# A change to a kernel

A Trainium2 kernel in Tile. Each change is traced through the code before it is run; then its result is given, and at the end why.

## The inputs

From the reference program:

~~~python
D_MODEL = 1024
BATCH = 1
SEQ = 512
DEPTH = 2
N_MIXERS = 2
N_S5_LAYERS = (DEPTH + 1) // 2
N_ATTN_LAYERS = DEPTH // 2
S5_GROUP = 16
S5_GROUPS = D_MODEL // S5_GROUP
S5_STATE = 64
S5_DT_MIN = 1e-3
S5_DT_MAX = 1e-1
S5_EIG_CLIP = -1e-4
ATTN_HEAD_DIM = 64
ATTN_HEADS = D_MODEL // (2 * ATTN_HEAD_DIM)
Q_BLOCK = 128
REL_BUCKETS = 32
REL_MAX_DIST = 128
D_FF = 2816
CONV_WIDTH = 3
NORM_EPS = 1e-6
SUBLN_EPS = 1e-5
kernel_name = "hybrid_s5_diffattn_convffn_encoder"
_drawn_inputs = setup_inputs
def setup_inputs(seed: int = 0) -> dict:
    key = jax.random.key(seed)
    ks = jax.random.split(key, 32)
    nA, nB = N_S5_LAYERS, N_ATTN_LAYERS
    G, P, C = S5_GROUPS, S5_STATE, S5_GROUP
    D, F, dh = D_MODEL, D_FF, ATTN_HEAD_DIM
    nrm = jax.random.normal
    f32 = jnp.float32
    lam_im_base = jnp.pi * jnp.arange(P, dtype=f32)
    return {
        "x": nrm(ks[0], (BATCH, SEQ, D), f32),
        "rel_bias": 0.5 * nrm(ks[1], (REL_BUCKETS, ATTN_HEADS), f32),
        "norm_mix_g": 1.0 + 0.02 * nrm(ks[2], (DEPTH, D), f32),
        "norm_ffn_g": 1.0 + 0.02 * nrm(ks[3], (DEPTH, D), f32),
        "final_norm_g": 1.0 + 0.02 * nrm(ks[4], (D,), f32),
        "s5_lambda_re": -0.5 + 0.01 * nrm(ks[5], (nA, 2, G, P), f32),
        "s5_lambda_im": lam_im_base + 0.01 * nrm(ks[6], (nA, 2, G, P), f32),
        "s5_log_step": jax.random.uniform(ks[7], (nA, 2, G), f32,
                                          minval=math.log(S5_DT_MIN), maxval=math.log(S5_DT_MAX)),
        "s5_b_re": nrm(ks[8], (nA, 2, G, P, C), f32) * (0.5 / C) ** 0.5,
        "s5_b_im": nrm(ks[9], (nA, 2, G, P, C), f32) * (0.5 / C) ** 0.5,
        "s5_c_re": nrm(ks[10], (nA, 2, G, C, P), f32) * (0.5 / P) ** 0.5,
        "s5_c_im": nrm(ks[11], (nA, 2, G, C, P), f32) * (0.5 / P) ** 0.5,
        "s5_d": nrm(ks[12], (nA, D), f32),
        "s5_glu_w": nrm(ks[13], (nA, D, D), f32) * D ** -0.5,
        "s5_glu_b": 0.01 * nrm(ks[14], (nA, D), f32),
        "attn_w_qkv": nrm(ks[15], (nB, D, 3 * D), f32) * D ** -0.5,
        "attn_lambda_q1": 0.1 * nrm(ks[16], (nB, dh), f32),
        "attn_lambda_k1": 0.1 * nrm(ks[17], (nB, dh), f32),
        "attn_lambda_q2": 0.1 * nrm(ks[18], (nB, dh), f32),
        "attn_lambda_k2": 0.1 * nrm(ks[19], (nB, dh), f32),
        "attn_subln_g": 1.0 + 0.02 * nrm(ks[20], (nB, 2 * dh), f32),
        "attn_w_o": nrm(ks[21], (nB, D, D), f32) * D ** -0.5,
        "ffn_w_up": nrm(ks[22], (DEPTH, D, 2 * F), f32) * D ** -0.5,
        "ffn_conv_w": nrm(ks[23], (DEPTH, CONV_WIDTH, 2 * F), f32) * CONV_WIDTH ** -0.5,
        "ffn_conv_b": 0.01 * nrm(ks[24], (DEPTH, 2 * F), f32),
        "ffn_w_down": nrm(ks[25], (DEPTH, F, D), f32) * F ** -0.5,
    }
def setup_inputs(seed=0):
    import zlib
    import numpy as np
    out = dict(_drawn_inputs(seed))
    spreads = {}
    factors = {'norm_ffn_g': 2.976,
     'final_norm_g': 24.284,
     's5_lambda_re': 200.0,
     's5_glu_b': 8.0,
     'attn_subln_g': 84.306,
     'ffn_conv_b': 4.931,
     's5_lambda_im': 24.32,
     's5_log_step': 25.515,
     's5_b_re': 33.728,
     's5_b_im': 33.56,
     's5_c_re': 33.704,
     's5_c_im': 33.4}
    for name, (base, spread) in spreads.items():
        noise = np.random.default_rng([zlib.crc32(name.encode()), seed]).standard_normal(out[name].shape)
        drawn = base * np.exp(spread * noise) if base else spread * noise
        out[name] = __import__('jax').numpy.asarray(drawn.astype(out[name].dtype))
    for name, factor in factors.items():
        out[name] = (out[name] * factor).astype(out[name].dtype)
    return out
~~~

## The kernel

This version passes the check below. Parts that the changes do not touch are left out, as marked.

~~~python
import math
from contextlib import ExitStack
import numpy as np
import concourse.bass as bass
import concourse.tile as tile
from concourse import mybir
from concourse._compat import with_exitstack
F32 = mybir.dt.float32
F32R = mybir.dt.float32r
I32 = mybir.dt.int32
AF = mybir.ActivationFunctionType
ALU = mybir.AluOpType
AX = mybir.AxisListType
PSUM = bass.MemoryType.PSUM
D = 1024
T = 512
NF = 22
# ... lines 18 to 27 left out
C_GLUB, C_MIX1, C_FFN0, C_FFN1, C_FIN, C_CW, C_CB, C_SUB = 0, 8, 16, 24, 32, 40, 304, 392
NVEC = 393
DBG = None
@with_exitstack
def trunk(ctx, tc, xs, xt, sp, bx, cx, sv, vec, lamv, biasw, wglu, wup, wdn, wv, wqk, wo, out):
    nc = tc.nc
    V, S, G, PE, SY = nc.vector, nc.scalar, nc.gpsimd, nc.tensor, nc.sync
    def pool(name, bufs, side=None, space=None):
        kw = dict(name=name, bufs=bufs, reuse_waits="tile")
        if side:
            kw["side"] = side
        if space:
            kw["space"] = space
        return tc.alloc_tile_pool(**kw)
    ctx.enter_context(tc.manual_schedule())
    const = pool("const", 1, "left")
    hup = pool("hup", 1, "left")
    ap_ = pool("arena", 4, "left")
    def arena(dt, shape, name):
        return ap_.tile(shape, dt, tag="A", name=name)
    u = hup.tile([128, 64, 64], F32, tag="hu", name="u")
    s5c = pool("s5c", 1, "left")
# ... lines 50 to 53 left out
    vect = const.tile([128, NVEC], F32, name="vect")
    izp = pool("iz", 1, "left")
    IZ = izp.tile([128, 64, 2, 2, 32], F32, name="IZ")
    syp = pool("syp", 4, "left")
# ... lines 58 to 62 left out
    bxt = arena(F32, [128, 2, 2048], "bxt")
    SY.dma_start(out=spt, in_=sp)
    SY.dma_start(out=svt, in_=sv)
    for i in range(4):
        SY.dma_start(out=u[:, 16 * i:16 * i + 16], in_=xs[:, 1024 * i:1024 * i + 1024])
    SY.dma_start(out=bxt, in_=bx)
    SY.dma_start(out=cxt, in_=cx)
    SY.dma_start(out=vect, in_=vec)
# ... lines 71 to 74 left out
    ident = svt[:, 224:352]
    ones = const.tile([128, 1], F32, name="ones")
    V.memset(ones, 1.0)
    units = [(wglu[i], 2048) for i in range(4)]
    def ffn_units(l):
        us = [(wup[l, j], 2048) for j in range(12)]
        us += [(wdn[l, m], 1408) for m in range(8)]
        us += [(wup[l, j], 2048) for j in range(12, 22)]
        us += [(wdn[l, 8 + m], 1408) for m in range(8)]
        return us
    units += ffn_units(0)
    units += [(wv[i], 1024) for i in range(8)]
    units += [(wqk[h // 2, h % 2], 1024) for h in range(16)]
    units += [(wo[i], 2048) for i in range(4)]
    units += ffn_units(1)
    class WStream:
        def __init__(self):
            self.raw, self.hl, self.nd, self.ns, self.cur = {}, {}, 0, 0, -1
        def dma(self):
            i = self.nd
            if i < len(units):
                src, n = units[i]
                r = self.rawp.tile([128, 2048], F32, tag="raw", name=f"raw{i}")
# ... lines 98 to 130 stand in the diff
        live = list(gens)
        while live:
            for g in list(live):
                try:
                    next(g)
                except StopIteration:
                    live.remove(g)
    ps1 = pool("ps1", 1, space=PSUM)
    sq = arena(F32, [128, 4096], "sq")
    tsc = arena(F32, [128, 4096], "tsc")
    uf = u.rearrange("p g j -> p (g j)")
    nxt = [0]
    def tmp(n=64):
        o = nxt[0]
        nxt[0] += n
        assert nxt[0] <= 4096
        return tsc[:, o:o + n]
    ssp = ps1.tile([128, 512], F32, tag="k", name="ssp", bufs=2)
    for i in range(4):
        S.activation(sq[:, 1024 * i:1024 * i + 1024], uf[:, 1024 * i:1024 * i + 1024], AF.Square)
    for i in range(8):
        PE.matmul(ssp, lhsT=bd, rhs=sq[:, 512 * i:512 * i + 512], start=(i == 0), stop=(i == 7))
    def gain(g0, g1):
        for gi in range(g0, g1):
            S.activation(u[:, gi], u[:, gi], AF.Copy, scale=gnu[:, gi:gi + 1])
    lre, lim, lst = spt[:, 0], spt[:, 1], spt[:, 2]
    def vexp(dst, z):
        n, r, p = tmp(), tmp(), tmp()
        V.tensor_scalar(z, z, -87.0, 88.0, op0=ALU.max, op1=ALU.min)
        yield
        V.tensor_scalar(n, z, LOG2E, MAGIC, op0=ALU.mult, op1=ALU.add)
        yield
        V.tensor_scalar(n, n, MAGIC, None, op0=ALU.subtract)
        yield
        V.scalar_tensor_tensor(r, n, -LN2_HI, z, op0=ALU.mult, op1=ALU.add)
        yield
        V.scalar_tensor_tensor(r, n, -LN2_LO, r, op0=ALU.mult, op1=ALU.add)
        yield
        V.tensor_scalar(p, r, EXP_C[7], None, op0=ALU.mult)
        yield
        for k in range(6, 0, -1):
            V.scalar_tensor_tensor(p, p, EXP_C[k], r, op0=ALU.add, op1=ALU.mult)
            yield
        V.tensor_scalar(r.bitcast(I32), n, 127.0, 8388608.0, op0=ALU.add, op1=ALU.mult)
        yield
        V.scalar_tensor_tensor(dst, p, 1.0, r, op0=ALU.add, op1=ALU.mult)
        yield
    step, mag, ang, nn, rr, sh, cs, sn, zz = (tmp() for _ in range(9))
    nr, den, q1, q2, q3, q4 = (tmp() for _ in range(6))
    def ch_den():
        V.tensor_scalar(lre, lre, -1e-4, None, op0=ALU.min)
        yield
        V.tensor_tensor(q1, lre, lre, op=ALU.mult)
        yield
        V.tensor_tensor(q2, lim, lim, op=ALU.mult)
        yield
        V.tensor_tensor(den, q1, q2, op=ALU.add)
# ... lines 188 to 190 left out
    def ch_ang():
        V.tensor_tensor(ang, step, lim, op=ALU.mult)
        yield
        V.tensor_scalar(nn, ang, 1.0 / (2 * math.pi), MAGIC, op0=ALU.mult, op1=ALU.add)
        yield
        V.tensor_scalar(nn, nn, MAGIC, None, op0=ALU.subtract)
        yield
        V.scalar_tensor_tensor(rr, nn, -TWO_PI_1, ang, op0=ALU.mult, op1=ALU.add)
        yield
        V.scalar_tensor_tensor(rr, nn, -TWO_PI_2, rr, op0=ALU.mult, op1=ALU.add)
        yield
        V.scalar_tensor_tensor(rr, nn, -TWO_PI_3, rr, op0=ALU.mult, op1=ALU.add)
        yield
        V.tensor_scalar(rr, rr, PI_CLAMP, -PI_CLAMP, op0=ALU.min, op1=ALU.max)
        S.activation(sh, rr, AF.Sin, scale=0.5)
        S.activation(sn, rr, AF.Sin)
# ... lines 207 to 210 left out
        V.tensor_tensor(cs, sh, sh, op=ALU.mult)
        yield
        V.tensor_scalar(cs, cs, -2.0, 1.0, op0=ALU.mult, op1=ALU.add)
        yield
    def ch_mag():
        V.tensor_tensor(zz, step, lre, op=ALU.mult)
# ... lines 217 to 223 left out
    FRh = tmp(512).rearrange("p (k d) -> p k d", d=64)
    FIh = tmp(512).rearrange("p (k d) -> p k d", d=64)
    V.tensor_tensor(PRh[:, 1], mag, cs, op=ALU.mult)
    V.tensor_tensor(PIh[:, 1], mag, sn, op=ALU.mult)
    mbuf = [tmp(256) for i in range(4)] + [tmp(64) for i in range(4)]
    def cmul(orr, oi, ar, ai, br, bi, n, alt=0):
# ... lines 230 to 232 left out
        V.tensor_tensor(v[0], ar, br, op=ALU.mult)
        yield
        V.tensor_tensor(v[1], ai, bi, op=ALU.mult)
        yield
        V.tensor_tensor(v[2], ar, bi, op=ALU.mult)
        yield
        V.tensor_tensor(v[3], ai, br, op=ALU.mult)
        yield
        V.tensor_tensor(orr, v[0], v[1], op=ALU.subtract)
        yield
        V.tensor_tensor(oi, v[2], v[3], op=ALU.add)
        yield
    def pk(k, n=1):
        if n == 1:
            return PRh[:, k], PIh[:, k]
        return [x[:, k:k + 1].to_broadcast([128, n, 64]) for x in (PRh, PIh)]
    def ch_f():
        V.tensor_scalar(nr, PRh[:, 1], -1.0, None, op0=ALU.add)
# ... lines 251 to 253 left out
        V.tensor_tensor(q1, nr, lre, op=ALU.mult)
# ... lines 255 to 257 left out
        V.tensor_tensor(q2, nr, lim, op=ALU.mult)
        yield
        V.tensor_tensor(q1, q1, q3, op=ALU.add)
        yield
        V.tensor_tensor(q4, q4, q2, op=ALU.subtract)
# ... lines 263 to 275 left out
    def ftab(g4):
        f = F[g4] = ps1.tile([128, 2, 2, 8, 16], F32, tag="F", name="F", bufs=2)
        for dr in range(2):
            for ti, tab in enumerate((FRh, FIh)):
                src = tab[64 * dr:64 * dr + 64, :, g4 * 16:g4 * 16 + 16]
                if dr == 0:
                    src = src[:, ::-1]
                for ri in range(2):
                    dst = f[64 * ri:64 * ri + 64, dr, ti]
                    sg = 1.0 if ri + ti == 0 else -1.0
                    if g4 == 0 and dr == 1:
                        V.tensor_scalar(dst, src, sg, None, op0=ALU.mult)
                    else:
                        S.mul(dst, src, sg)
# ... lines 290 to 293 left out
    def tok():
        ss, ms, rt = tmp(), tmp(), tmp()
        V.tensor_reduce(ss, ssp.rearrange("p (g j) -> p j g", j=64), axis=AX.X, op=ALU.add)
        V.tensor_scalar(ms, ss, 1.0 / D, 1e-6, op0=ALU.mult, op1=ALU.add)
        rsqrt(rst, ms, rt)
    def unorm(c):
        ub = u[:, 8 * c:8 * c + 8]
        G.tensor_tensor(ub, ub, rst.unsqueeze(1).to_broadcast([128, 8, 64]), op=ALU.mult)
    ddg = vs.tile([128, 16, 16], F32, name="ddg")
    G.tensor_tensor(
        ddg, dq.unsqueeze(2).to_broadcast([128, 16, 16]), dmask.unsqueeze(1).to_broadcast([128, 16, 16]), op=ALU.mult
# ... lines 305 to 309 left out
    def bc(x, d0):
        return x[:, d0:d0 + 8].unsqueeze(2).to_broadcast([128, 8, 8, 16])
    def kbc(tab):
        return tab.rearrange("p k d -> p d k").unsqueeze(3).to_broadcast([128, 8, 8, 16])
# ... lines 314 to 317 left out
    def wbuild():
        for b4 in range(4):
            wt = arena(F32, [128, 2, 16, 8, 16], f"W{b4}")
            W.append(wt)
            for hf in range(2):
                for dr in range(2):
                    d0 = dr * 64 + (2 * b4 + hf) * 8
                    dst = wt[:, dr, hf * 8:hf * 8 + 8]
# ... lines 326 to 361 left out
    for b in range(18):
        p2, dr = divmod(b, 2)
        if b < 16:
            d0 = dr * 64 + p2 * 8
            f = F[p2 // 2]
            fl = (p2 % 2) * 8
# ... lines 368 to 385 left out
        if b < 16:
# ... lines 387 to 399 left out
            if dr == 1:
                kq = vs.tile([128, 2, 2, 128], F32, tag="kq", name="kq", bufs=2)
                S.copy(kq, kps)
# ... lines 403 to 410 left out
            for _ in range(4):
                next(fgen, None)
        if b % 2 == 0 and b >= 2:
            kq = kqs[b // 2 - 1]
            V.tensor_tensor(kq[:, 0, :, 112:128], kq[:, 0, :, 112:128], kq[:, 1, :, 0:16], op=ALU.add)
            V.tensor_tensor(kq[:, 0, :, 112:128], kq[:, 0, :, 112:128], ddg[:, b - 2:b], op=ALU.add)
        if b % 2 == 1 and b >= 3:
            kt(b // 2 - 1, kqs.pop(b // 2 - 1))
        if b == 1:
            chains(cmul(*pk(3), *pk(1), *pk(2), 1), cmul(*pk(5), *pk(1), *pk(4), 1, alt=1))
            chains(cmul(PRh[:, 6:9], PIh[:, 6:9], PRh[:, 2:5], PIh[:, 2:5], *pk(4, 3), 3))
            for dr in range(2):
                for ri in range(2):
                    for tab, src in ((PR, PRh), (PI, PIh)):
                        G.tensor_scalar(tab[64 * ri:64 * ri + 64, :, 64 * dr:64 * dr + 64], src[64 * dr:64 * dr + 64, 1:9],
                                        -1.0 if tab is PI and ri == 0 else 1.0, None, op0=ALU.mult)
            for e in range(2):
                for dr in range(2):
                    rows = slice(64 * dr, 64 * dr + 64)
                    av, iv = (x[rows, 8].rearrange("p (r e) -> p r e", e=2)[:, :, e] for x in (PRh, PIh))
                    for c0, src, sg in ((32 * dr, av, 1.0), (64 + 64 * dr, iv, 1.0), (96 + 64 * dr, iv, -1.0)):
                        G.tensor_scalar(sct[64 * e:64 * e + 64, c0:c0 + 32], src, sg, None, op0=ALU.mult)
    for _ in wgen:
# ... lines 434 to 436 left out
    tp = pool("tp", 1, "left")
    TT = tp.tile([128, 8, 64, 16], F32, name="TT")
    for t in range(8):
        SY.dma_start(out=TT[0:16 * (t + 1), t], in_=KF[16 * (7 - t):128])
        if t < 7:
            SY.dma_start(out=TT[16 * (t + 1):128, t], in_=KB[16:16 * (8 - t)])
    ps2 = pool("ps2", 1, space=PSUM)
    yb = {}
    scp = ps2.tile([128, 512], F32, tag="scp", name="scp", bufs=1)
    S.copy(scp[:, 0:192], sct)
    ARt = scp[:, 0:64].rearrange("p (d r) -> p d r", d=2)
    AIt = scp[:, 64:192].rearrange("p (d i r) -> p d i r", d=2, i=2)
    acc = [ps2.tile([128, 2, 32], F32, tag=f"acc{i}", name=f"acc{i}", bufs=1) for i in range(2)]
    def intra(bk):
        yp = ps2.tile([128, 4, 8, 16], F32, tag="yp", name="yp", bufs=5)
        yb[bk] = yp
        for pl in range(4):
            for e in range(2):
                gi = (bk * 4 + pl) * 2 + e
                PE.matmul(yp[64 * e:64 * e + 64, pl], lhsT=u[:, gi], rhs=TT[:, :, gi], start=(pl == 0), stop=False,
                          skip_group_check=True)
    NB = 5
    ys = [s5c.tile([128, 4, 8, 16], F32, name=f"ys{i}") for i in range(8 - NB)]
    for bk in range(NB, 8):
        intra(bk)
        S.copy(ys[bk - NB], yb.pop(bk))
# ... lines 463 to 467 left out
    def out_half(bk, half, dr):
        yp = yb[bk]
        j0 = 32 * half
        for pl in range(4):
            pr = bk * 4 + pl
            for e in range(2):
                gl = (pr % 8) * 2 + e
                r0 = 64 * e + j0
                PE.matmul(yp[r0:r0 + 32, pl], lhsT=IZ[:, j0:j0 + 32, dr, e, pr], rhs=W[pr // 8][:, dr, gl],
                          start=False, stop=True, skip_group_check=True, tile_position=(0, r0))
    for s in range(64):
        sl = s % 8
        cur = St[:, sl]
        if s < 63:
            if sl == 7:
                Sn = syp.tile([128, 8, 2, 2, 32], F32, tag="yy", name="St")
                nx = Sn[:, 0]
            else:
                Sn = St
                nx = St[:, sl + 1]
            for dr in range(2):
                V.tensor_tensor(acc[dr], cur[:, dr], ARt[:, dr].unsqueeze(1).to_broadcast([128, 2, 32]), op=ALU.mult)
                V.tensor_tensor(scr0[:, dr], cur[:, dr, ::-1], AIt[:, dr], op=ALU.mult)
            for dr in range(2):
                V.tensor_tensor(acc[dr], acc[dr], scr0[:, dr], op=ALU.add)
            for dr in range(2):
                j = s if dr == 0 else 63 - s
                V.tensor_tensor(nx[:, dr], acc[dr], IZ[:, j, dr], op=ALU.add)
        if sl == 7:
            b8 = s - 7
            for dr in range(2):
                for e in range(2):
                    for ri in range(2):
                        src = St[64 * e:64 * e + 64, :, dr, ri]
                        if dr == 0:
                            dst = IZ[64 * ri:64 * ri + 64, b8:b8 + 8, dr, e]
                        else:
                            dst = IZ[64 * ri:64 * ri + 64, 56 - b8:64 - b8, dr, e]
                            src = src[:, ::-1]
                        S.copy(dst, src)
# ... lines 508 to 513 left out
    ws.rawp = pool("raw", 2, "right")
    ws.whl = pool("whl", 2, "right")
    ws.dma()
    ws.dma()
    gx = [None, None]
    def ghl(m):
        i = (m % 4) * 2 + m // 4
        t = gx[i // 4]
        return t[:, i % 4, 0], t[:, i % 4, 1]
    Yt = {}
    def out_fin(bk):
        if bk >= NB:
            yb[bk] = ps2.tile([128, 4, 8, 16], F32, tag="yp", name="yp", bufs=5)
            for pl in range(4):
                pr = bk * 4 + pl
                for dr in range(2):
                    for e in range(2):
                        PE.matmul(yb[bk][64 * e:64 * e + 64, pl], lhsT=IZ[:, :, dr, e, pr],
                                  rhs=W[pr // 8][:, dr, (pr % 8) * 2 + e], start=(pl + dr == 0), stop=True,
                                  skip_group_check=True)
# ... lines 534 to 538 left out
        Y = Yt[bk // 2]
        dst = Y[:, :, (bk % 2) * 4:(bk % 2) * 4 + 4]
        src = yb.pop(bk).rearrange("p r t c -> p t r c")
        if bk >= NB:
            V.tensor_tensor(dst, src, ys[bk - NB].rearrange("p r t c -> p t r c"), op=ALU.add)
        elif bk % 2 == 0:
            S.copy(dst, src)
        else:
            V.tensor_copy(dst, src)
    def gelu(blk):
        Y = Yt.pop(blk)
        if blk % 2 == 0:
            gx[blk // 2] = arena(F32R, [128, 4, 2, 512], f"gx{blk}")
        for e in range(2):
            tr = ps2.tile([128, 64, 8], F32, tag="yp", name="tr", bufs=5)
            for t in range(8):
                PE.transpose(tr[:, :, t], Y[64 * e:64 * e + 64, t].rearrange("p r c -> p (r c)"),
                             ident[64 * e:64 * e + 64, 64 * e:64 * e + 64])
            gt = syp.tile([128, 512], F32, tag="yy", name="gt")
            S.activation(gt, tr.rearrange("p j t -> p (j t)"), AF.Gelu_apprx_tanh)
            ghi, glo = ghl(e * 4 + blk)
            S.activation(ghi, gt, AF.Copy)
            V.tensor_tensor(glo, gt, ghi.bitcast(F32), op=ALU.subtract)
    for blk in range(4):
# ... lines 563 to 565 left out
            gelu(blk - 1)
        if blk == 1:
            ws.split(0)
            ws.split(1)
    gelu(3)
    h = hup.tile([128, 8, 512], F32, tag="hu", name="h")
    for i in range(2):
        SY.dma_start(out=h[:, 4 * i:4 * i + 4], in_=xt[:, 2048 * i:2048 * i + 2048].rearrange("p (m t) -> p m t", t=512))
    ps2.release()
    syp.release()
    izp.release()
    s5c.release()
    xnp = pool("xnp", 1, "left")
    wk = pool("wk", 1, "left")
    xhi = xnp.tile([128, 8, 512], F32R, name="xhi")
    xlo = xnp.tile([128, 8, 512], F32R, name="xlo")
    psd = [None]
    def mm3(ps, wh, wl, xh, xl, first, last):
        PE.matmul(ps, lhsT=wh, rhs=xh, start=first, stop=False)
# ... lines 585 to 616 stand in the diff
    gl = pool("glu", 1, "left")
    lamt = gl.tile([128, 4, 64], F32, name="lamt")
    S.dma_start(out=lamt, in_=lamv)
    lt = gl.tile([128, 2, 64], F32, name="lt")
    lsum = gl.tile([128, 4], F32, name="lsum")
    for i in range(2):
        V.tensor_tensor(lt[:, i], lamt[:, 2 * i], lamt[:, 2 * i + 1], op=ALU.mult)
        V.tensor_reduce(lsum[:, i:i + 1], lt[:, i], axis=AX.X, op=ALU.add)
    S.activation(lsum[:, 2:4], lsum[:, 0:2], AF.Exp)
    nlam = const.tile([128, 1], F32, name="nlam")
    V.tensor_tensor(nlam, lsum[:, 3:4], lsum[:, 2:3], op=ALU.subtract)
    V.tensor_scalar(nlam, nlam, -LAMBDA_INIT, None, op0=ALU.add)
    gsub = const.tile([128, 1], F32, name="gsub")
    V.tensor_scalar(gsub, vect[:, C_SUB:C_SUB + 1], 1.0 - LAMBDA_INIT, None, op0=ALU.mult)
# ... lines 631 to 641 stand in the diff
                o = (ml * 8 + k) * 128
# ... lines 643 to 658 stand in the diff
            G.memset(t[:, 0:514:513], 0.0)
# ... lines 660 to 734 stand in the diff
            ws.split(1)
            for kl in range(2):
                k = un * 2 + kl
                for q in range(4):
                    xh, xl = xhi[:, k, 128 * q:128 * q + 128], xlo[:, k, 128 * q:128 * q + 128]
                    wk_h, wk_l = wh[:, kl * 512:kl * 512 + 512], wl[:, kl * 512:kl * 512 + 512]
                    PE.matmul(vps[q], lhsT=xh, rhs=wk_h, start=(k == 0), stop=False)
                    PE.matmul(vps[q], lhsT=xh, rhs=wk_l, start=False, stop=False)
                    PE.matmul(vps[q], lhsT=xl, rhs=wk_h, start=False, stop=(k == 7))
            if eh == 0 and un == 1:
                rtok = rstd_stat(ssum[0], D, 1e-6)
                rtk = const.tile([128, 4], F32, name="rtk")
                V.tensor_copy(rtk, rtok)
            if eh == 0 and un == 2:
                rbt = rstd_bcast(rtk, D)
        for q in range(4):
            hi, lo = vsl[eh][:, q, 0], vsl[eh][:, q, 1]
# ... lines 752 to 778 stand in the diff
    wop = {}
    def owt(hf, m):
# ... lines 781 to 787 stand in the diff
    def osum(hf, m, ps, ks):
        wh, wl = owt(hf, m)
        for k in ks:
            o = ((m % 4) * 4 + k) * 128
            mm3(ps, wh[:, o:o + 128], wl[:, o:o + 128], ot[hf][:, k, 0], ot[hf][:, k, 1], k == 0, k == 3)
    def oadd(hf, m, ps, first=False):
        V.tensor_tensor(h[:, m], ps, h[:, m], op=ALU.add)
        if hf == 1:
            norm_part(m, C_FFN1, first)
    def ofull(hf, m):
        def f():
            ps = bank("pj", "po")
            osum(hf, m, ps, range(4))
            oadd(hf, m, ps)
        return f
    sc, mxs, pds, biases = {}, {}, {}, {}
    def load_bias(hd):
        biases[hd] = at.tile([128, 896], F32, tag="bias", name="bias", bufs=2)
        SY.dma_start(out=biases[hd], in_=biasw[hd])
    def scores(i):
        hd, q = divmod(i, 4)
        t = qk[hd]
        mx = mxs[i] = at.tile([128, 8], F32, tag="mx", name="mx", bufs=4)
        pss = [bank("sc", "sc") for _ in range(2)]
        for n, (a, b) in enumerate(((0, 2), (0, 3), (1, 2))):
            for c in range(2):
                r = slice(64 * c, 64 * c + 64)
                PE.matmul(pss[c], lhsT=t[r, a, 128 * q:128 * q + 128], rhs=t[r, b], start=(n == 0), stop=(n == 2))
        sc[i] = []
        for c in range(2):
            s = at.tile([128, 512], F32, tag=f"s{c}", name="s", bufs=3 - c)
            V.tensor_tensor_reduce(s, pss[c], biases[hd][:, 384 - 128 * q:896 - 128 * q], op0=ALU.add, op1=ALU.max,
# ... lines 820 to 832 stand in the diff
        pds[i] = s0
    ptt = arena(F32R, [128, 4, 2, 512], "pt")
    def transp(i):
        pd = pds.pop(i)
        q = i % 4
        ps = bank("tr", "ptp").rearrange("p (k t) -> p k t", t=128)
        for kt in range(4):
            PE.transpose(ps[:, kt], pd[:, 128 * kt:128 * kt + 128], ident)
        hi, lo = ptt[:, :, 0, 128 * q:128 * q + 128], ptt[:, :, 1, 128 * q:128 * q + 128]
        S.activation(hi, ps, AF.Copy)
        return lambda: V.tensor_tensor(lo, ps, hi.bitcast(F32), op=ALU.subtract)
    pvs = {}
    def pv(hd):
        ps = bank("pv", "pvp")
        for kt in range(4):
# ... lines 848 to 872 stand in the diff
    fill += [ofull(0, m) for m in range(8)]
    fill = fill[::-1]
    def fl(n=1):
# ... lines 876 to 948 stand in the diff
    xnp.release()
    ws.whl.release()
    ws.rawp.release()
    ap_.release()
    hup.release()
    const.release()
def _buckets():
    rel = np.arange(-511, 512)
    n = np.abs(rel)
    nf = np.maximum(n, 1).astype(np.float32)
    large = 8 + (np.log(nf / np.float32(8)) / np.float32(math.log(128 / 8)) * np.float32(8)).astype(np.int32)
    large = np.minimum(large, 15)
    return np.where(rel > 0, 16, 0) + np.where(n < 8, n, large)
def _layout(i):
    f = np.ascontiguousarray
    a = {k: np.asarray(v) for k, v in i.items()}
    x = a["x"][0]
    r = {}
# ... lines 967 to 998 left out
    vec[:, C_MIX1:C_MIX1 + 8] = cols(a["norm_mix_g"][1])
    vec[:, C_FFN0:C_FFN0 + 8] = cols(a["norm_ffn_g"][0])
    vec[:, C_FFN1:C_FFN1 + 8] = cols(a["norm_ffn_g"][1])
    vec[:, C_FIN:C_FIN + 8] = cols(a["final_norm_g"])
    vec[:, C_CW:C_CW + 264] = cols(a["ffn_conv_w"])
    vec[:, C_CB:C_CB + 88] = cols(a["ffn_conv_b"])
# ... lines 1005 to 1013 left out
    w = a["ffn_w_up"].reshape(2, 8, 128, 2, NF, 128)
    r["wup"] = f(w.transpose(0, 4, 2, 3, 1, 5).reshape(2, NF, 128, 2048))
# ... lines 1016 to 1026 left out
def kernel(**inputs):
# ... lines 1028 to 1037 left out
    return np.ascontiguousarray(y.reshape(128, 8, 512).transpose(2, 1, 0).reshape(1, T, D))
~~~

## The check

Each version is built for the chip and then run in the instruction-level simulator with its race detector on. The run must end, and the outputs must be finite and agree with the reference within bounds. A version can fail by a data race, a semaphore race, a deadlock, NaN or inf, wrong values, a read of memory that it has not written, or a refusal by the build. The simulator fills memory that was never written with NaN and refuses most reads of bytes that still belong to an earlier tile. Tile gives a tile its slot at its first write; tiles of one tag take their slots in the order in which the code first writes them, while other ready work may be reordered; a deadlock over slots is found when the kernel is built. The race detector takes semaphore waits and drains, with what follows from them, as order. Queue order serves between TensorE's matmuls and transposes, except in the row-tile case below; on another engine it does not order a compute instruction's write after an earlier compute instruction's read, whatever the distance. It also counts as data races, when nothing orders them, two engines on one PSUM bank and 32-partition quadrant, reads included; two matmuls from different row tiles of one tiling mode into one bank and quadrant; and two Pool instructions in which different Q7 cores both read or both write the same 16 partitions, the cores being counted from each operand's start partition. A wait on an engine's compute instruction covers its earlier compute instructions. Most reads of SBUF or PSUM bytes last written under another tensor's name are refused, padding included.

## Change 1, to the kernel above

~~~diff
--- before.py
+++ after.py
@@ -98,33 +98,40 @@
                 SY.dma_start(out=r[:, 0:n], in_=src)
                 self.raw[i] = r
                 self.nd += 1
-        def split(self, half):
+        def split(self, half, parts="hl"):
             i = self.ns
             if i >= len(units):
                 return
             n = units[i][1]
-            if half == 0:
+            if half == 0 and "h" in parts:
                 self.hl[i] = (
                     self.whl.tile([128, 2048], F32R, tag="hi", name=f"hi{i}"),
                     self.whl.tile([128, 2048], F32R, tag="lo", name=f"lo{i}"),
                 )
             h0, h1 = (0, n // 256 * 128) if half == 0 else (n // 256 * 128, n)
             hi, lo = self.hl[i]
-            S.activation(hi[:, h0:h1], self.raw[i][:, h0:h1], AF.Copy)
-            V.tensor_tensor(lo[:, h0:h1], self.raw[i][:, h0:h1], hi[:, h0:h1].bitcast(F32), op=ALU.subtract)
-            if half == 1:
-                del self.raw[i]
-                self.ns += 1
+            if "h" in parts:
+                S.activation(hi[:, h0:h1], self.raw[i][:, h0:h1], AF.Copy)
+            if "l" in parts:
+                V.tensor_tensor(lo[:, h0:h1], self.raw[i][:, h0:h1], hi[:, h0:h1].bitcast(F32), op=ALU.subtract)
+                if half == 1:
+                    del self.raw[i]
+                    self.ns += 1
         def start(self):
             self.cur += 1
             while self.nd < min(self.cur + 3, len(units)):
                 self.dma()
             return self.hl.pop(self.cur)
     ws = WStream()
-    def rsqrt(dst, src, tmp, iters=3):
+    def rsqrt(dst, src, tmp, iters=3, V=V):
         V.tensor_scalar(dst.bitcast(I32), src.bitcast(I32), -0.5, 1597463007.0, op0=ALU.mult, op1=ALU.add)
         for _ in range(iters):
             V.tensor_tensor(tmp, dst, dst, op=ALU.mult)
+            if V is G:
+                V.tensor_tensor(tmp, tmp, src, op=ALU.mult)
+                V.tensor_scalar(tmp, tmp, -0.5, 1.5, op0=ALU.mult, op1=ALU.add)
+                V.tensor_tensor(dst, dst, tmp, op=ALU.mult)
+                continue
             V.scalar_tensor_tensor(tmp, tmp, -0.5, src, op0=ALU.mult, op1=ALU.mult)
             V.scalar_tensor_tensor(dst, tmp, 1.5, dst, op0=ALU.add, op1=ALU.mult)
     def chains(*gens):
@@ -585,32 +592,42 @@
         PE.matmul(ps, lhsT=wh, rhs=xl, start=False, stop=False)
         PE.matmul(ps, lhsT=wl, rhs=xh, start=False, stop=last)
     ssum = [None]
+    pend = []
+    def settle():
+        for f in pend:
+            f()
+        pend.clear()
     def norm_part(m, gcol, first, split=True):
-        sqt = wk.tile([128, 512], F32, tag="sqt", name="sqt", bufs=1)
+        settle()
+        if split:
+            gc = vect[:, gcol + m:gcol + m + 1]
+            S.activation(xhi[:, m], h[:, m], AF.Copy, scale=gc)
+            pend.append(lambda: V.scalar_tensor_tensor(
+                xlo[:, m], h[:, m], gc, xhi[:, m].bitcast(F32), op0=ALU.mult, op1=ALU.subtract))
+        sqt = wk.tile([128, 512], F32, tag="sqt", name="sqt", bufs=2)
         S.activation(sqt, h[:, m], AF.Square)
         if first:
             ssum[0] = wk.tile([128, 512], F32, tag="ssum", name="ssum", bufs=1)
             G.tensor_copy(ssum[0], sqt)
         else:
             G.tensor_tensor(ssum[0], ssum[0], sqt, op=ALU.add)
-        if split:
-            gc = vect[:, gcol + m:gcol + m + 1]
-            S.activation(xhi[:, m], h[:, m], AF.Copy, scale=gc)
-            V.scalar_tensor_tensor(xlo[:, m], h[:, m], gc, xhi[:, m].bitcast(F32), op0=ALU.mult, op1=ALU.subtract)
-    def rstd_stat(src, n, eps):
+    def rstd_stat(src, n, eps, V=V):
         st = psd[0].tile([128, 512], F32, tag="aux", name="st", bufs=1)
         for q in range(4):
             PE.matmul(st[:, q:q + 1], lhsT=src[:, 128 * q:128 * q + 128], rhs=ones, start=True, stop=True)
         t3 = wk.tile([128, 3, 4], F32, tag="t3", name="t3", bufs=2)
-        V.tensor_scalar(t3[:, 0], st[:, 0:4], 1.0 / n, eps, op0=ALU.mult, op1=ALU.add)
-        rsqrt(t3[:, 1], t3[:, 0], t3[:, 2])
+        if V is G:
+            S.activation(t3[:, 0], st[:, 0:4], AF.Copy, bias=eps, scale=1.0 / n)
+        else:
+            V.tensor_scalar(t3[:, 0], st[:, 0:4], 1.0 / n, eps, op0=ALU.mult, op1=ALU.add)
+        rsqrt(t3[:, 1], t3[:, 0], t3[:, 2], V=V)
         return t3[:, 1]
     def rstd_bcast(rt, n):
         rp = psd[0].tile([128, 512], F32, tag="aux", name="rp", bufs=1)
         for q in range(4):
             PE.matmul(rp[:, 128 * q:128 * q + 128], lhsT=rt[:, q:q + 1].to_broadcast([128, 128]), rhs=ident,
                       start=True, stop=True)
-        rb = wk.tile([128, 512], F32, tag=f"rb{n}", name="rb", bufs=1)
+        rb = wk.tile([128, 512], F32, tag="rb" if n == D else "ssum", name="rb", bufs=1)
         S.copy(rb, rp)
         return rb
     psd[0] = pool("ps3", 1, space=PSUM)
@@ -631,11 +648,19 @@
     hb = gl.tile([128, 8], F32, name="hb")
     V.tensor_scalar(hb, vect[:, C_GLUB:C_GLUB + 8], 0.5, None, op0=ALU.mult)
     korder = [0, 4, 1, 5, 2, 6, 3, 7]
+    gsum = []
+    def gate_sum(m):
+        gsum.append(gl.tile([128, 512], F32, tag="gs", name="gs", bufs=2))
+        G.tensor_tensor(gsum[-1], *(x.bitcast(F32) for x in ghl(m)), op=ALU.add)
+    gate_sum(0)
     for un in range(4):
         wh, wl = ws.start()
         for ml in range(2):
             m = 2 * un + ml
-            ws.split(ml)
+            ws.split(ml, "h")
+            gs = gsum.pop()
+            if m < 7:
+                gate_sum(m + 1)
             ps = psd[0].tile([128, 512], F32, tag="mm", name="ps", bufs=6)
             for ki, k in enumerate(korder):
                 ghi, glo = ghl(k)
@@ -643,16 +668,16 @@
                 mm3(ps, wh[:, o:o + 128], wl[:, o:o + 128], ghi, glo, ki == 0, ki == 7)
             th = gl.tile([128, 512], F32, tag="th", name="th", bufs=2)
             S.activation(th, ps, AF.Tanh, bias=hb[:, m:m + 1], scale=0.5)
-            ghi, glo = ghl(m)
-            gs = gl.tile([128, 512], F32, tag="gs", name="gs", bufs=2)
-            G.tensor_tensor(gs, ghi.bitcast(F32), glo.bitcast(F32), op=ALU.add)
+            ws.split(ml, "l")
             V.scalar_tensor_tensor(th, th, 1.0, gs, op0=ALU.add, op1=ALU.mult)
             V.scalar_tensor_tensor(h[:, m], th, 0.5, h[:, m], op0=ALU.mult, op1=ALU.add)
             norm_part(m, C_FFN0, m == 0)
     if DBG:
         SY.dma_start(out=DBG["h1"], in_=h.rearrange("p m t -> p (m t)"))
     gl.release()
-    def ffn(l, next_gcol, split_next, hook):
+    settle()
+    fst = []
+    def ffn(l, next_gcol):
         fp = pool(f"ffn{l}", 1, "left")
         tpb = [fp.tile([128, 514], F32, name=f"tpb{i}") for i in range(4)]
         for t in tpb:
@@ -660,75 +685,112 @@
         _, rb = None, None
         acts = {}
         state = {"rb": None, "slot": None, "nt": 0}
+        later = []
+        def evac(j, gv, ps):
+            tb = tpb[state["nt"] % 4]
+            state["nt"] += 1
+            c = gv * NF + j
+            cw = [vect[:, C_CW + (l * 3 + i) * 44 + c:C_CW + (l * 3 + i) * 44 + c + 1] for i in range(3)]
+            cb = vect[:, C_CB + l * 44 + c:C_CB + l * 44 + c + 1]
+            V.tensor_tensor(tb[:, 1:513], ps, state["rb"], op=ALU.mult)
+            acc = fp.tile([128, 512], F32, tag="acc", name="acc", bufs=4)
+            S.activation(acc, tb[:, 1:513], AF.Identity, bias=cb, scale=cw[1])
+            flush()
+            later.append(lambda: conv(j, gv, tb, cw, acc))
+        def conv(j, gv, tb, cw, acc):
+            V.scalar_tensor_tensor(acc, tb[:, 0:512], cw[0], acc, op0=ALU.mult, op1=ALU.add)
+            V.scalar_tensor_tensor(acc, tb[:, 2:514], cw[2], acc, op0=ALU.mult, op1=ALU.add)
+            if gv == 0:
+                S.activation(acc, acc, AF.Silu)
+                state["gate"] = acc
+                return
+            a0 = state["gate"]
+            if j % 4 == 0:
+                state["slot"] = arena(F32R, [128, 4, 2, 512], f"act{l}_{j}")
+            hi, lo = (state["slot"][:, j % 4, i] for i in range(2))
+            V.tensor_tensor(a0, a0, acc, op=ALU.mult)
+            S.activation(hi, a0, AF.Copy)
+            later.append(lambda: V.tensor_tensor(lo, a0, hi.bitcast(F32), op=ALU.subtract))
+            acts[j] = (hi, lo)
+        def flush():
+            todo = later[:]
+            later.clear()
+            for f in todo:
+                f()
+        def upmm(w, gv, k, ps):
+            o = (gv * 8 + k) * 128
+            mm3(ps, w[0][:, o:o + 128], w[1][:, o:o + 128], xhi[:, k], xlo[:, k], k == 0, k == 7)
         def up(j):
-            wh, wl = ws.start()
-            accs = []
-            def evac(gv, ps):
-                tb = tpb[state["nt"] % 4]
-                state["nt"] += 1
-                c = gv * NF + j
-                cw = [vect[:, C_CW + (l * 3 + i) * 44 + c:C_CW + (l * 3 + i) * 44 + c + 1] for i in range(3)]
-                cb = vect[:, C_CB + l * 44 + c:C_CB + l * 44 + c + 1]
-                V.tensor_tensor(tb[:, 1:513], ps, state["rb"], op=ALU.mult)
-                acc = fp.tile([128, 512], F32, tag="acc", name="acc", bufs=4)
-                S.activation(acc, tb[:, 1:513], AF.Identity, bias=cb, scale=cw[1])
-                V.scalar_tensor_tensor(acc, tb[:, 0:512], cw[0], acc, op0=ALU.mult, op1=ALU.add)
-                V.scalar_tensor_tensor(acc, tb[:, 2:514], cw[2], acc, op0=ALU.mult, op1=ALU.add)
-                accs.append(acc)
+            w = ws.start()
+            if j == 0:
+                ws.split(0)
+                pss = [psd[0].tile([128, 512], F32, tag="mm", name="ps", bufs=6) for _ in range(2)]
+                for k in range(8):
+                    for gv in range(2):
+                        upmm(w, gv, k, pss[gv])
+                ws.split(1)
+                state["first"] = pss, rstd_stat(ssum[0], D, 1e-6)
+                return
             for gv in range(2):
-                ws.split(gv)
+                ws.split(gv, "h")
                 ps = psd[0].tile([128, 512], F32, tag="mm", name="ps", bufs=6)
                 for k in range(8):
-                    o = (gv * 8 + k) * 128
-                    mm3(ps, wh[:, o:o + 128], wl[:, o:o + 128], xhi[:, k], xlo[:, k], k == 0, k == 7)
-                    if j == 0 and gv == 1 and k == 0:
-                        rt = rstd_stat(ssum[0], D, 1e-6)
-                    if j == 0 and gv == 1 and k == 6:
+                    upmm(w, gv, k, ps)
+                    if j == 1 and gv == 0 and k == 5:
+                        ws.split(0, "l")
+                        pss, rt = state["first"]
                         state["rb"] = rstd_bcast(rt, D)
-                if j == 0 and gv == 0:
-                    ps0 = ps
-                    continue
-                if j == 0:
-                    evac(0, ps0)
-                evac(gv, ps)
-            if j % 4 == 0:
-                state["slot"] = arena(F32R, [128, 4, 2, 512], f"act{l}_{j}")
-            sl = state["slot"]
-            S.activation(accs[0], accs[0], AF.Silu)
-            V.tensor_tensor(accs[0], accs[0], accs[1], op=ALU.mult)
-            S.activation(sl[:, j % 4, 0], accs[0], AF.Copy)
-            V.tensor_tensor(sl[:, j % 4, 1], accs[0], sl[:, j % 4, 0].bitcast(F32), op=ALU.subtract)
-            acts[j] = (sl[:, j % 4, 0], sl[:, j % 4, 1])
+                        evac(0, 0, pss[0])
+                        evac(0, 1, pss[1])
+                evac(j, gv, ps)
+                if j > 1 or gv == 1:
+                    ws.split(gv, "l")
         def down(hf):
+            flush()
             for m in range(8):
                 wh, wl = ws.start()
+                if m == 0:
+                    flush()
                 ws.split(0)
                 ws.split(1)
                 ps = psd[0].tile([128, 512], F32, tag="mm", name="ps", bufs=6)
                 for k in range(11):
                     ah, al = acts[hf * 11 + k]
                     mm3(ps, wh[:, k * 128:k * 128 + 128], wl[:, k * 128:k * 128 + 128], ah, al, k == 0, k == 10)
+                    if hf == 1 and l == 1 and m == 7 and k == 8:
+                        st = psd[0].tile([128, 512], F32, tag="aux", name="st", bufs=1)
+                        for q in range(4):
+                            PE.matmul(st[:, q:q + 1], lhsT=ssum[0][:, 128 * q:128 * q + 128], rhs=ones, start=(q == 0),
+                                      stop=False, skip_group_check=True)
                 V.tensor_tensor(h[:, m], ps, h[:, m], op=ALU.add)
-                if hf == 1:
-                    norm_part(m, next_gcol, m == 0, split_next)
+                if hf == 1 and l == 0:
+                    norm_part(m, next_gcol, m == 0)
+                elif hf == 1 and m < 7:
+                    norm_part(m, next_gcol, m == 0, False)
+                    S.activation(hg[m], h[:, m], AF.Copy, scale=vect[:, next_gcol + m:next_gcol + m + 1])
+                elif hf == 1:
+                    sq7 = wk.tile([128, 512], F32, tag="sqt", name="sqt", bufs=2)
+                    S.activation(sq7, h[:, m], AF.Square)
+                    fst[:] = st, sq7
         for j in range(12):
             up(j)
         down(0)
         for j in range(12, 22):
             up(j)
         down(1)
+        settle()
         fp.release()
-    ffn(0, C_MIX1, True, None)
+    ffn(0, C_MIX1)
     psd[0].release()
     if DBG:
         SY.dma_start(out=DBG["h2"], in_=h.rearrange("p m t -> p (m t)"))
     at = pool("attn", 1, "left")
     psd[0] = pool("ps4", 1, space=PSUM)
     def bank(tag, name):
-        return psd[0].tile([128, 512], F32, tag=tag, name=name, bufs={"sc": 2, "tr": 2, "pj": 2, "pv": 1, "aux": 1}[tag])
+        return psd[0].tile([128, 512], F32, tag=tag, name=name, bufs={"sc": 3, "tr": 1, "pj": 2, "pv": 1, "aux": 1}[tag])
     vsl = [arena(F32R, [128, 4, 2, 512], f"v{i}") for i in range(2)]
     for eh in range(2):
-        vps = [bank(t, "vps") for t in (("sc", "sc", "tr", "tr"), ("pj", "pj", "pv", "sc"))[eh]]
+        vps = [bank(t, "vps") for t in (("sc", "sc", "sc", "tr"), ("pj", "pj", "pv", "sc"))[eh]]
         for un in range(4):
             wh, wl = ws.start()
             ws.split(0)
@@ -752,27 +814,36 @@
             S.activation(hi, vps[q], AF.Copy, scale=rtk[:, q:q + 1])
             V.scalar_tensor_tensor(lo, vps[q], rtk[:, q:q + 1], hi.bitcast(F32), op0=ALU.mult, op1=ALU.subtract)
     qk = {}
+    post = []
+    hold = []
+    def flush():
+        for f in post:
+            f()
+        post[:] = hold
+        hold.clear()
     def proj(hd, which):
         st = {}
+        def evac(ps):
+            if which == 0:
+                qk[hd] = at.tile([128, 4, 512], F32R, tag="qk", name="qkt", bufs=2)
+            tq = at.tile([128, 512], F32, tag="tq", name="tq", bufs=1)
+            V.scalar_tensor_tensor(tq, ps, 0.125 if which == 0 else 1.0, rbt, op0=ALU.mult, op1=ALU.mult)
+            t = qk[hd]
+            S.activation(t[:, 2 * which], tq, AF.Copy)
+            V.tensor_tensor(t[:, 2 * which + 1], tq, t[:, 2 * which].bitcast(F32), op=ALU.subtract)
         def part(k0):
             def f():
                 if k0 == 0:
                     st["w"] = ws.start()
                     st["ps"] = bank("pj", "pj")
-                    if which == 0:
-                        qk[hd] = at.tile([128, 4, 512], F32R, tag="qk", name="qkt", bufs=2)
-                if k0 < 4:
-                    ws.split(k0 // 2)
+                if k0 % 4 == 0:
+                    ws.split(k0 // 4)
                 wh, wl = st["w"]
                 for k in range(k0, k0 + 2):
                     mm3(st["ps"], wh[:, k * 128:k * 128 + 128], wl[:, k * 128:k * 128 + 128], xhi[:, k], xlo[:, k],
                         k == 0, k == 7)
                 if k0 == 6:
-                    tq = at.tile([128, 512], F32, tag="tq", name="tq", bufs=1)
-                    V.scalar_tensor_tensor(tq, st["ps"], 0.125 if which == 0 else 1.0, rbt, op0=ALU.mult, op1=ALU.mult)
-                    t = qk[hd]
-                    S.activation(t[:, 2 * which], tq, AF.Copy)
-                    V.tensor_tensor(t[:, 2 * which + 1], tq, t[:, 2 * which].bitcast(F32), op=ALU.subtract)
+                    (hold if which == 0 and hd > 1 else post).append(lambda: evac(st["ps"]))
             return f
         return [part(k0) for k0 in (0, 2, 4, 6)]
     ot = {}
@@ -781,7 +852,7 @@
         un = 2 * hf + m // 4
         if un not in wop:
             wop[un] = ws.start()
-            if un < 3:
+            if un < 2:
                 ws.split(0)
                 ws.split(1)
         return wop[un]
@@ -820,13 +891,15 @@
                                    scale=1.0, scalar=-3.0e38, accum_out=mx[:, c:c + 1])
             sc[i].append(s)
         V.tensor_scalar(mx[:, 2:4], mx[:, 0:2], -1.0, None, op0=ALU.mult)
+    def expo(i):
+        mx = mxs[i]
         for c in range(2):
             S.activation(sc[i][c], sc[i][c], AF.Exp, bias=mx[:, 2 + c:3 + c], accum_out=mx[:, 4 + c:5 + c])
     def norm1(i):
         mx = mxs[i]
         V.reciprocal(mx[:, 6:8], mx[:, 4:6])
         V.tensor_tensor(mx[:, 7:8], mx[:, 7:8], nlam, op=ALU.mult)
-        G.tensor_scalar(sc[i][1], sc[i][1], mx[:, 7:8], None, op0=ALU.mult)
+        S.activation(sc[i][1], sc[i][1], AF.Copy, scale=mx[:, 7:8])
     def norm2(i):
         s0, s1 = sc.pop(i)
         V.scalar_tensor_tensor(s0, s0, mxs.pop(i)[:, 6:7], s1, op0=ALU.mult, op1=ALU.add)
@@ -848,25 +921,30 @@
             c0 = 128 * (hd % 4)
             vh, vl = (vsl[hd // 4][:, kt, i, c0:c0 + 128] for i in range(2))
             mm3(ps, vh, vl, ptt[:, kt, 0], ptt[:, kt, 1], kt == 0, kt == 3)
-        sqt = wk.tile([128, 512], F32, tag="sqt", name="sqt", bufs=1)
+        sqt = wk.tile([128, 512], F32, tag="sqt", name="sqt", bufs=2)
         S.activation(sqt, ps, AF.Square)
         pvs[hd] = (ps, sqt)
-    def sub1(hd):
-        pvs[hd] += (rstd_stat(pvs[hd][1], 128, 1e-5),)
+    def sub1(hd, eng=G):
+        pvs[hd] += (rstd_stat(pvs[hd][1], 128, 1e-5, eng),)
     def sub2(hd):
         ps, _, rt = pvs.pop(hd)
         rb = rstd_bcast(rt, 128)
+        pvs[hd] = (ps, rb)
+    def sub3(hd):
+        ps, rb = pvs.pop(hd)
         tq = at.tile([128, 512], F32, tag="tq", name="tq", bufs=1)
         V.scalar_tensor_tensor(tq, ps, gsub, rb, op0=ALU.mult, op1=ALU.mult)
         if hd % 4 == 0:
             ot[hd // 4] = arena(F32R, [128, 4, 2, 512], f"o{hd}")
         o = ot[hd // 4]
         S.activation(o[:, hd % 4, 0], tq, AF.Copy)
-        V.tensor_tensor(o[:, hd % 4, 1], tq, o[:, hd % 4, 0].bitcast(F32), op=ALU.subtract)
+        post.insert(0, lambda: V.tensor_tensor(o[:, hd % 4, 1], tq, o[:, hd % 4, 0].bitcast(F32), op=ALU.subtract))
     load_bias(0)
     load_bias(1)
     for f in proj(0, 0) + proj(0, 1):
         f()
+        flush()
+    flush()
     fill = []
     for hd in range(1, 8):
         fill += proj(hd, 0) + proj(hd, 1)
@@ -876,73 +954,98 @@
         for _ in range(n):
             if fill:
                 fill.pop()()
-    fl(2)
+    fl(4)
     for i in range(32):
         hd, q = divmod(i, 4)
         if q == 0 and 0 < hd < 7:
             load_bias(hd + 1)
-        scores(i)
-        if i >= 6 and i % 4 == 2:
-            pv((i - 6) // 4)
-        lo = transp(i - 2) if i >= 2 else None
+        if i >= 9 and q == 1:
+            sub3((i - 9) // 4)
         if i >= 1:
             norm1(i - 1)
+        scores(i)
+        late = i >= 6 and i % 4 == 2
+        lo = transp(i - 2) if i >= 2 and not late else None
+        if late:
+            pv((i - 6) // 4)
+        expo(i)
         if lo:
             lo()
-        fl()
         if i >= 1:
             norm2(i - 1)
-        if i >= 6 and i % 4 == 3:
-            sub1((i - 7) // 4)
+        if late:
+            transp(i - 2)()
+        flush()
+        if i < 26:
+            fl()
+        if i >= 8 and q == 0:
+            sub2((i - 8) // 4)
         fl()
-        if i >= 8 and i % 4 == 0:
-            sub2((i - 8) // 4)
+        if late:
+            sub1((i - 6) // 4)
     sub2(6)
+    norm1(31)
+    pp = {}
+    def part(m, tag):
+        pp[m] = bank(tag, "po")
+        osum(1, m, pp[m], range(3))
+    fl()
     lo = transp(30)
-    norm1(31)
     lo()
     norm2(31)
-    fl(8)
-    pp = {}
-    for m in range(2):
-        pp[m] = bank("sc", "po")
-        osum(1, m, pp[m], range(3))
-    lo = transp(31)
-    lo()
-    for m in range(2, 4):
-        pp[m] = bank("pj", "po")
-        osum(1, m, pp[m], range(3))
+    sub3(6)
+    flush()
+    fl()
+    part(0, "sc")
+    transp(31)()
+    ws.split(0)
+    ws.split(1)
+    part(1, "sc")
     pv(7)
-    m = 4
-    pp[m] = bank("tr", "po")
-    osum(1, m, pp[m], range(3))
-    sub1(7)
-    m = 5
-    pp[m] = bank("tr", "po")
-    osum(1, m, pp[m], range(3))
+    part(2, "sc")
+    sub1(7, V)
+    part(3, "tr")
     sub2(7)
+    part(4, "pj")
+    sub3(7)
+    flush()
     for n, m in enumerate(range(8)):
         if m not in pp:
-            pp[m] = bank("pj", "po")
-            osum(1, m, pp[m], range(3))
+            part(m, ("pj", "pv", "sc")[m - 5])
         osum(1, m, pp[m], [3])
         oadd(1, m, pp[m], n == 0)
-        if m in (3, 4):
-            ws.split(m - 3)
+        if m in (3, 5):
+            ws.split(m // 4)
+    settle()
     if DBG:
         SY.dma_start(out=DBG["h3"], in_=h.rearrange("p m t -> p (m t)"))
     at.release()
     psd[0].release()
     psd[0] = pool("ps5", 1, space=PSUM)
-    ffn(1, C_FIN, False, None)
+    fin = pool("fin", 1, "left")
+    hg = [fin.tile([128, 512], F32, name=f"hg{m}") for m in range(8)]
+    ffn(1, C_FIN)
     if DBG:
         SY.dma_start(out=DBG["h4"], in_=h.rearrange("p m t -> p (m t)"))
-    fin = pool("fin", 1, "left")
-    rb = rstd_bcast(rstd_stat(ssum[0], D, 1e-6), D)
-    for m in range(8):
-        y = fin.tile([128, 512], F32, tag="y", name="y", bufs=4)
-        V.scalar_tensor_tensor(y, h[:, m], vect[:, C_FIN + m:C_FIN + m + 1], rb, op0=ALU.mult, op1=ALU.mult)
-        (SY if m % 2 == 0 else S).dma_start(out=out[:, 512 * m:512 * m + 512], in_=y)
+    st, sq7 = fst
+    for q in range(4):
+        PE.matmul(st[:, q:q + 1], lhsT=sq7[:, 128 * q:128 * q + 128], rhs=ones, start=False, stop=True,
+                  skip_group_check=True)
+    t3 = wk.tile([128, 3, 4], F32, tag="t3", name="t3", bufs=2)
+    V.tensor_scalar(t3[:, 0], st[:, 0:4], 1.0 / D, 1e-6, op0=ALU.mult, op1=ALU.add)
+    rsqrt(t3[:, 1], t3[:, 0], t3[:, 2])
+    rp = psd[0].tile([128, 512], F32, tag="aux", name="rp", bufs=1)
+    for q in range(4):
+        PE.matmul(rp[:, 128 * q:128 * q + 128], lhsT=t3[:, 1, q:q + 1].to_broadcast([128, 128]), rhs=ident,
+                  start=True, stop=True)
+    rb = wk.tile([128, 512], F32, tag="rb", name="rb", bufs=1)
+    S.copy(rb, rp)
+    for m, eng in ((0, V), (5, G), (1, V), (2, V), (6, G), (3, V), (4, V), (7, V)):
+        if m == 7:
+            V.scalar_tensor_tensor(hg[m], h[:, m], vect[:, C_FIN + m:C_FIN + m + 1], rp, op0=ALU.mult, op1=ALU.mult)
+        else:
+            eng.tensor_tensor(hg[m], hg[m], rp if eng is V else rb, op=ALU.mult)
+        (SY if m in (0, 2, 4, 6) else S).dma_start(out=out[:, 512 * m:512 * m + 512], in_=hg[m])
     psd[0].release()
     fin.release()
     wk.release()
~~~

### Trace

1. Diff by hunk.
- `WStream.split` gains `parts`; tags hi/lo (2 slots each), raw (2 slots).
- `rsqrt` gains an engine argument and a G branch.
- `norm_part` defers its xlo write to `settle()`; sqt goes to 2 bufs.
- `rstd_stat` gains an engine. `rstd_bcast` uses tag "rb" for D, "ssum" for 128.
- GLU: gate sums are made one trip ahead.
- `ffn`: evac/conv split with `later`; up(0) interleaves two banks; last statistic is split over `st`.
- Attention banks: sc 3, tr 1, pj 2, pv 1, aux 1. `post`/`hold` defer evacuations; expo, sub3 and late pv are new.
- Tail: `part`, one moved wo split, final norm through `hg`.

2. `parts`: does each unit still get hi and lo before its matmuls? GLU: `split(ml,"h")`, matmuls, `split(ml,"l")`, for ml 0 and 1; `ns` rises at half 1's "l", before the next `start()`. up(j>1) is the same per gv. up(1): gv 0 does "h", then at k==5 `ws.split(0, "l")`; the later guard `j > 1 or gv == 1` skips a second one; gv 1 does both. Raw slots: `start()` with cur=c loads c+2 into the slot of c, already split. The hi slot for c+1 is that of c-1, whose matmuls are issued.

3. `norm_part`: the lambda holds its own call's `m` and `gc`. Does h[:, m] change before it runs? Each trip adds only into its own h[:, m]. Last trips close at `settle()` after `gl.release()`, before `fp.release()`, and before `at.release()`; xhi and xlo live in xnp.

4. GLU gate: gs has 2 slots. Trip m pops gs(m), then `gate_sum(m + 1)` takes the slot of gs(m-1), read by V in trip m-1. Trip 7 makes none. All gx halves are written by then.

5. Can acc (4 slots) deadlock? Order g(j-1), a(j-1), g(j), a(j), g(j+1). g(j+1) needs a freed slot; g(j-1)'s is free after lo(j-1), which reads a0 = g(j-1). conv(j-1,1) runs in evac(j,0)'s flush and queues lo; evac(j,1)'s flush runs it. So it precedes g(j+1). j=0: evac(0,0), evac(0,1), evac(1,0) run in order after `state["rb"]`. tpb rotates over 4 while conv lags by one. In down, the first `flush()` runs conv(11,1) or conv(21,1), and the m==0 flush runs its lo before any matmul reads it. Arena slots 0,4,8,12,16: the fifth follows down(0)'s reads of the first.

6. G branch: t3 is SBUF. `S.activation(t3[:, 0], st[:, 0:4], AF.Copy, bias=eps, scale=1.0 / n)` does the PSUM read, so G never touches PSUM. Algebra: d*(1.5-0.5*s*d*d), the same Newton step. All Pool operands start at partition 0 with full width, so each core reads its own partitions. The magic constant is the same fp32 form as on V.

7. Tag "ssum" shared with the 128-wide rb: is a live ssum overwritten? ffn's ssum is last read at eh 0, un 1. rb(hd) is written in sub2 at i=4hd+8 and read in sub3 at 4hd+9. After sub3(7), `norm_part` with first allocates ssum. `rbt` sits in "rb", untouched until ffn(1), after its last evac.

8. Fill count: 56 proj parts + 8 ofull = 64. `fl(4)`=4, first fl for i<26 = 26, second fl = 32, tail 2: 64. Iteration i runs index 2i+4 (i<26) and 2i+5. qk(hd) which=1 finishes at index 8hd-1, i=4hd-3, and is flushed at i=4hd-2, before scores(4hd). For hd > 1, which=0 ends at i=4hd-5, is held, and is flushed at 4hd-3. qk slot: hd-2's scores are over. pj (2): which=0 of hd+1 starts at i=4hd-2 after flush, needing the bank flushed by 4hd-3. which=1 starts at i=4hd, after flush 4hd-2. ofull 0 runs at i=26, after flush 26 and after sub3(3) at i=21.

9. tq has one slot, and sub3's lo is deferred. Could an evac's tq come first? `post.insert(0, ...)` puts lo ahead of it.

10. ptt: pv(hd) at i=4hd+6 needs transp(4hd+3), at i=4hd+5, and precedes transp(4hd+4), which `late` moves after pv. The tr bank (1): every transp's lo is called before the next transp. The pv bank (1): sub3(hd) at 4hd+9, pv(hd+1) at 4hd+10. s0 (3): transp(i) at i+2, scores(i+3) afterwards. s1 (2): norm2(i) at i+1.

11. sc has 3 banks for 2 tiles per call, so bank A takes row tile 0, then later row tile 64. Is that a row-tile conflict? Queue order would not serve. Between them lies `V.tensor_tensor_reduce(s, pss[c], ...)`, which waits for the first group, and the slot's reuse waits for that read. A semaphore path orders them. Within one call the two banks differ. The total is 8 banks.

12. Tail: both fl calls precede `part(0, "sc")`, so wo1 is finished. Its owt starts wo2, which un=1 split. The explicit splits make wo3 in wo1's slot, before part(4) starts it. Heads 4..6 are ready: sub3(6), then flush. Banks: sc for 0-2, tr after transp(31), pj for 4 and 5, pv for 6 after sub3(7), sc for 7 after oadd 0. At m=3 the split takes wo2's slot just after `osum(1, 3, ..., [3])`. m=5 splits half 1, before up(0).

13. Final statistic: ssum holds m 0..6 at k==8 of m=7. start at q==0 clears the bank's bits, and q 1..3 overwrite clear columns. The Trainium skill's PSUM page says a later matmul without first_mm adds where the bit is set, so sq7 adds in all four. No other aux tile comes between. hg[0..6] are scaled in down, and hg[7] is first written by its own final operation. G uses `rb` in SBUF, V uses `rp`.

14. Space: wk is 4+2+2 KiB against 2+2+2+2. fin+ffn1 is about 16+16.1 KiB; the unchanged attn pool is about 35 KiB in the same place beside the same other pools. No growth of the peak.

15. No fault is found. The riskiest new access is the row-tile change on an sc bank, closed by the V reduction that reads each tile before reuse; next is the deferred pj evacuation, closed by flush coming before `fl()`. Some doubt remains over the integer-bitcast operation on G and builder checks. The forecast is a pass.

Verdict before the run: it passes the check (chance of passing: 84 in 100).

### Result

The version passed the check.

## Why change 1 passed

A near version deadlocked:

~~~text
DeadlockException: Deadlock detected!
Tile raw60_5965 (needed by I-5966, InstDMACopy from kernel.py::98) is waiting for a slot of tag 'raw' of pool 'raw' (bufs=2); all of that tag's slots are held by raw58_5733, raw59_5842.
Tile tq_5900 (needed by I-5901, InstTensorScalarPtr from kernel.py::830) is waiting for a slot of tag 'tq' (without tag= or offset=, a tile's tag is its name) of pool 'attn' (bufs=1); all of that tag's slots are held by tq_5868.
Tile pj_5967 (needed by I-5972, InstMatmult from kernel.py::591) is waiting for a slot of tag 'pj' (without tag= or offset=, a tile's tag is its name) of pool 'ps4' (bufs=2); all of that tag's slots are held by pj_5735, pj_5844.
[cut]
~~~

From that version to this one:

~~~diff
--- before.py
+++ after.py
@@ -939,5 +939,5 @@
         o = ot[hd // 4]
         S.activation(o[:, hd % 4, 0], tq, AF.Copy)
-        post.append(lambda: V.tensor_tensor(o[:, hd % 4, 1], tq, o[:, hd % 4, 0].bitcast(F32), op=ALU.subtract))
+        post.insert(0, lambda: V.tensor_tensor(o[:, hd % 4, 1], tq, o[:, hd % 4, 0].bitcast(F32), op=ALU.subtract))
     load_bias(0)
     load_bias(1)
~~~

The place closest to breaking is the single `tq` slot (`bufs=1`), now that `sub3` defers its last read of `tq`. At i = 9, `sub3(0)` writes a `tq` and queues its `lo` subtraction. `post` already holds the evacuation of `proj(3, 0)`. Its last part ran at i = 7 and went to `hold`, and the flush at i = 8 moved it into `post`. That evacuation takes a new `tq`.

`post.insert(0, ...)` issues the subtraction first, so the old `tq` is released before the next one is needed. With `post.append`, V meets the evacuation first. It waits for the slot, while the subtraction that frees the slot stands behind it in V's order.

The near version's message fits this cycle: `tq_5900` waits for `tq_5868`. By the unit order, raw58 is `proj(4, 0)`'s weight, and the V subtraction of its second half, issued at i = 9 after the flush, is likely stuck behind the waiting evacuation in V's order, so raw60 has no slot. `pj_5735` and `pj_5844` are likely the banks of `proj(3, 0)` and `proj(3, 1)`, not yet evacuated.

The deciding rule comes from the code and the message: a tile's slot is freed only after its last access, here a read, which in a one-slot tag must not be queued behind the waiter on an in-order engine. The kernel before the change issued this subtraction at once inside `sub2`. The deadlock was found at build, so nothing reached a chip.

The trace in hindsight. The forecast was right. Step 9 decided it: it asked whether an evacuation's `tq` could come first and closed that with `post.insert(0, ...)`. Step 8 supplies the schedule, with the held evacuation flushed at 4hd-3, the iteration of a `sub3`. No step's conclusion is false, but two details are loose. In step 8 the index 2i+5 holds only for i < 26; from i = 26 one part runs per iteration, at index i+30, which still puts `ofull(0, 0)` at i = 26. Step 5's list of arena slots leaves out the sixth, at j = 20, which reuses the slot of j = 4 after `down(0)` has read it. Step 15 ranked the row-tile reuse of an sc bank and the `pj` evacuation above the `tq` order that the near version broke. The pass settles step 15's doubts over the bitcast operation on G and the builder checks, for build and simulator only. The account of the magic constant on G in step 6 was an assumption; a chip was not run.

To carry over. When a change defers the last read of a tile in a one-slot tag through a callback queue, list what the queue already holds at that trip and check that no earlier entry allocates the same tag.
